# Trunk block: feed-forward, GLA and HGRN mixer, second feed-forward

A Trainium2 kernel in Tile, and a series of changes to it. Each change is traced through the code, then its result is given.

The kernel keeps 288 token columns (256 prompt and 32 sample) in sixteen [128, 288] tiles `x[k]`, and runs a feed-forward layer, a gated linear-attention and HGRN mixer, and a second feed-forward layer. `Weights` streams weight units through three `raw` slots; the scalar engine writes a float32r high part, the vector engine writes the remainder, and `block` issues three matmuls per product into PSUM. Callbacks named `tick` spread other work between the matmuls of a block: `tick0` prepares later rows of `x`, and `tick1` sums squares and, at `k == 9`, computes the per-token scale `rt` and runs the functions queued in `late`. `Border` opens pools for extra weight slots and for `Fill`, which starts the next layer's products early from old `x` and new `y`. Data order comes from dependencies recorded as instructions are traced, while `issue_after` and `order` add scheduling edges on top.

## The inputs

The reference program's inputs, by name, type and shape:

~~~text
x_prompt: float32 [1, 256, 2048]
x_sample: float32 [8, 4, 2048]
state_gla: float32 [1, 8, 4, 128, 256]
state_hgrn: float32 [1, 8, 8, 128, 128]
norm_gains: float32 [1, 6, 2048]
ffn1_w_in: float32 [1, 2048, 11264]
ffn1_w_out: float32 [1, 5632, 2048]
ffn2_w_in: float32 [1, 2048, 11264]
ffn2_w_out: float32 [1, 5632, 2048]
mix_w_in: float32 [1, 2048, 7184]
gla_w_gate_up: float32 [1, 16, 512]
gla_b_gate: float32 [1, 512]
gla_norm: float32 [1, 256]
hgrn_gamma: float32 [1, 1024]
hgrn_norm: float32 [1, 128]
mix_w_out: float32 [1, 2048, 2048]
~~~

## The kernel

This version passes the check below. Parts that the changes do not touch are left out, as marked.

~~~python
import math
from contextlib import ExitStack
import concourse.bass as bass
import concourse.tile as tile
from concourse import mybir
from concourse.masks import make_identity
from concourse._compat import with_exitstack
F32 = mybir.dt.float32
F32R = mybir.dt.float32r
U8 = mybir.dt.uint8
AF = mybir.ActivationFunctionType
ALU = mybir.AluOpType
PSUM = bass.MemoryType.PSUM
P = 128
TP = 256
TS = 32
T = TP + TS
NB = 8
ST = 4
D = 2048
KT = D // P
DFF = 5632
CH = 512
NCH = DFF // CH
EPS = 1e-6
LEVELS = 8
QSCALE = 128.0 ** -0.5
RAW_BUFS = 3
HL_BUFS = 4
SCAN_LAG = 4
X_EARLY = 12
class Weights:
    def __init__(self, tc, rawp, hlp):
        self.tc, self.nc, self.rawp, self.hlp = tc, tc.nc, rawp, hlp
        self.srcs, self.raws, self.parts = [], {}, {}
        self.loaded = self.split = self.used = 0
        self.extra, self.extra_units = None, ()
        self.behind = None
    def begin_extra(self, pool, units):
        self.extra, self.extra_units = pool, units
    def add(self, src):
        self.srcs.append(src)
    def load(self):
        i, src = self.loaded, self.srcs[self.loaded]
        raw = self.rawp.tile([P, 1024], F32, name=f"raw{i}", tag="raw")
        if isinstance(src, list):
            for c, part in src:
                w = part.shape[2]
                self.nc.sync.dma_start(raw.rearrange("p (a b) -> p a b", b=512)[:, :, c:c + w], part)
        else:
            self.nc.sync.dma_start(raw.rearrange("p (a b) -> p a b", b=src.shape[2]), src)
        self.raws[i] = raw
        self.loaded += 1
    def fill(self):
        while self.loaded < min(len(self.srcs), self.split + RAW_BUFS):
            self.load()
    def part(self):
        for _ in self.pieces(1):
            pass
    def pieces(self, n):
        i = self.split
        raw = self.raws.pop(i)
        pool = self.extra if i in self.extra_units else self.hlp
        h = pool.tile([P, 1024], F32R, name=f"wh{i}", tag="wh")
        l = pool.tile([P, 1024], F32R, name=f"wl{i}", tag="wl")
        self.parts[i] = (h, l)
        self.split += 1
        for c in range(0, 1024, 1024 // n):
            c = slice(c, c + 1024 // n)
            i1 = self.nc.scalar.activation(h[:, c], raw[:, c], AF.Copy).ins
            i2 = self.nc.vector.tensor_tensor(l[:, c], raw[:, c], h[:, c].bitcast(F32), op=ALU.subtract).ins
            yield i1, i2
    def room(self):
        more = self.split in self.extra_units
        held = sum((i in self.extra_units) == more for i in range(self.used, self.split))
        return held < (2 if more else HL_BUFS)
    def ahead(self, most=99):
        if self.behind is not None:
            ins, self.behind = self.behind, None
            with self.tc.issue_after(ins):
                self.ahead(most)
            return
        self.fill()
        while self.split < len(self.srcs) and self.room() and most:
            self.part()
            self.fill()
            most -= 1
    def next(self):
        if self.used >= self.split:
            self.ahead()
        p = self.parts.pop(self.used)
        self.used += 1
        return p
@with_exitstack
def trunk_kernel(ctx, tc, x_prompt, x_sample, state_gla, state_hgrn, norm_gains, f1_in, f1_out, f2_in, f2_out,
# ... lines 96 to 98 left out
    V, S, G, PE = nc.vector, nc.scalar, nc.gpsimd, nc.tensor
    const = ctx.enter_context(tc.tile_pool(name="const", bufs=1))
    xpool = ctx.enter_context(tc.tile_pool(name="xpool", bufs=1))
    rawp = ctx.enter_context(tc.tile_pool(name="rawp", bufs=RAW_BUFS))
    hlp = ctx.enter_context(tc.tile_pool(name="hlp", bufs=HL_BUFS))
    mmp = ctx.enter_context(tc.tile_pool(name="mmp", bufs=5, space=PSUM))
    aux = ctx.enter_context(tc.tile_pool(name="aux", bufs=3, space=PSUM))
    sqp = ctx.enter_context(tc.tile_pool(name="sqp", bufs=2))
    colp = ctx.enter_context(tc.tile_pool(name="colp", bufs=2))
# ... lines 108 to 110 left out
    def order(ins, before):
        tc.add_manual_dep(ins, before.name, mybir.DependencyInfo(mybir.DependencyClass.NoSync,
                                                                 mybir.DependencyReason.DATA), reason="act table")
    def act_set(func):
        if cur["set"] != tables[func]:
            ins = S.preload_act_table_set(tables[func]).ins
            for u in cur["users"]:
                order(ins, u)
            cur.update(set=tables[func], load=ins, users=[])
    def act(out, in_, func, **kw):
        act_set(func)
        ins = S.activation(out, in_, func, **kw).ins
        order(ins, cur["load"])
        cur["users"].append(ins)
        return ins
    def mmtile(name):
        return mmp.tile([P, 512], F32, name=name, tag="mm")
    def auxtile(name):
        return aux.tile([P, 512], F32, name=name, tag="aux")
    W = Weights(tc, rawp, hlp)
    def block_units(w, col, k0, nk, width=512):
        per = 1024 // width
        for k in range(k0, k0 + nk, per):
            W.add(w[k * P:(k + per) * P, col:col + width].rearrange("(k p) c -> p k c", p=P))
    def pair_units(w, col0, col1, nk):
        for k in range(0, nk, 2):
            W.add([(256 * i, w[k * P:(k + 2) * P, c:c + 256].rearrange("(k p) c -> p k c", p=P))
                   for i, c in enumerate((col0, col1))])
    def ffn_ops():
        ops = [("in", 0, 1)]
        for c in range(1, NCH - 1):
            ops += [("in", c, 1), ("out", c - 1, 1)]
        return ops + [("in", NCH - 1, 1), ("out", NCH - 2, 2)]
    def ffn_units(w_in, w_out):
        for kind, c, n in ffn_ops():
            if kind == "in":
                block_units(w_in, c * CH, 0, KT)
                block_units(w_in, DFF + c * CH, 0, KT)
            else:
                for o in range(4):
                    block_units(w_out, o * 512, 4 * c, 4 * n)
    HORDER = [("hfq", 0), ("hi", 0), ("hfq", 1), ("hi", 1), ("hfq", 2), ("hfq", 3)]
    def wider(n):
        return {i for i in range(n - 44, n + 4) if i // 2 % 3 == (n + 2) // 2 % 3}
    ffn_units(f1_in[0], f1_out[0])
    mixer_start = len(W.srcs)
    mi = mix_in[0]
    for g in range(2):
# ... lines 159 to 167 left out
    for o in range(4):
        block_units(mix_out[0], o * 512, 0, KT)
    ffn2_start = len(W.srcs)
    ffn_units(f2_in[0], f2_out[0])
    ident = const.tile([P, P], F32, name="ident")
    make_identity(nc, ident)
    onesD = const.tile([P, P], F32, name="onesD")
    G.memset(onesD, 1.0 / D)
    epst = const.tile([P, 1], F32, name="epst")
    G.memset(epst, EPS)
    gate = const.tile([P, 3], F32, name="gate")
    prm = const.tile([P, 111], F32, name="prm")
    hg1 = const.tile([P, 2 * KT], F32, name="hg1")
    lb = const.tile([P, 8], F32, name="lb")
    omlb = const.tile([P, 8], F32, name="omlb")
    AHEAD = 4
    UPDATED = 8
    EARLY = 4
    x = [xpool.tile([P, T], F32, name=f"x{k}") for k in range(KT)]
    y = [xpool.tile([P, T], F32, name=f"y{k}") for k in range(KT)]
    xh = [xpool.tile([P, T], F32R, name=f"xh{k}") for k in range(KT)]
    xl = [xpool.tile([P, T], F32R, name=f"xl{k}") for k in range(KT)]
    rt = xpool.tile([P, T], F32, name="rt")
    rp = xpool.tile([P, T], F32, name="rp")
    acc = xpool.tile([P, T], F32, name="acc")
    def gain(i, k):
        return prm[:, i * KT + k:i * KT + k + 1]
    def split_to(parts, src, col):
        i1 = S.activation(parts[0], src, AF.Copy, scale=col).ins
        i2 = V.scalar_tensor_tensor(parts[1], src, col, parts[0].bitcast(F32), op0=ALU.mult, op1=ALU.subtract).ins
        return i1, i2
    def split_x(gi, k):
        return split_to((xh[k], xl[k]), x[k], gain(gi, k))
    first = ExitStack()
    ldp = first.enter_context(tc.tile_pool(name="ld", bufs=4, side="right"))
    stage = ldp.tile([96, P], F32, name="stage", bufs=1)
    stage2 = ldp.tile([P, P], F32, name="stage2", bufs=1)
    G.memset(stage2, 0.0)
    S.dma_start(stage, norm_gains.rearrange("o g (k p) -> (o g k) p", p=P))
    G.dma_start(stage2[0:4, :], gla_b.rearrange("o (k p) -> (o k) p", p=P))
    G.dma_start(stage2[4:12, :], hgrn_gamma.rearrange("o (k p) -> (o k) p", p=P))
    G.dma_start(stage2[12:14, :], gla_norm.rearrange("o (k p) -> (o k) p", p=P))
    G.dma_start(stage2[14:15, :], hgrn_norm)
    xins = []
    for s in range(4):
        xin = ldp.tile([P, 3, 512], F32, name=f"xin{s}", tag="xin")
        V.memset(xin[:, 2, :], 0.0)
        nc.sync.dma_start(xin[:, 0:2, :], x_prompt[0, :, s * 512:(s + 1) * 512].rearrange("(t p) c -> p t c", p=P))
        nc.sync.dma_start(xin[0:TS, 2, :], x_sample[:, :, s * 512:(s + 1) * 512].rearrange("b t c -> (b t) c"))
        xins.append(xin)
        if s < RAW_BUFS:
            W.load()
    tp = auxtile("tp_prm")
    PE.transpose(tp[:, 0:96], stage, ident[0:96, 0:96])
    V.tensor_copy(prm[:, 0:96], tp[:, 0:96])
    def x_tile(k):
        s, c = k // 4, slice(k % 4 * P, (k % 4 + 1) * P)
        tp = auxtile(f"tp_x{k}")
        for t in range(2):
            PE.transpose(tp[:, t * P:(t + 1) * P], xins[s][:, t, c], ident)
        PE.transpose(tp[:, TP:TP + P], xins[s][:, 2, c], ident)
        if k % 2:
            S.activation(x[k], tp[:, 0:T], AF.Copy)
        else:
            V.tensor_copy(x[k], tp[:, 0:T])
        return split_x(0, k)
    pin = ()
    for k in range(AHEAD):
        if k % 2 == 0:
            unit = W.pieces(2)
        for part in (lambda: x_tile(k), lambda: next(unit)):
            with ExitStack() as es:
                for i in pin:
                    es.enter_context(tc.issue_after(i))
                pin = part()
        if k % 2 == 1:
            W.fill()
    def prm2():
        tp = auxtile("tp_prm2")
        PE.transpose(tp[:, 0:P], stage2, ident)
        V.tensor_copy(prm[:, 96:111], tp[:, 0:15])
    V.tensor_scalar(hg1[:, 0:KT], prm[:, 16:32], 0.5, None, op0=ALU.mult)
    V.tensor_scalar(hg1[:, KT:], prm[:, 80:96], 0.5, None, op0=ALU.mult)
    def lower_bounds():
        gam = prm[:, 100:108]
        V.tensor_tensor(lb, gam, gam, op=ALU.max)
        V.tensor_tensor(lb, gam, lb, op=ALU.subtract)
        act(lb, lb, AF.Exp)
        V.reciprocal(omlb, lb)
        V.tensor_tensor(omlb, lb, omlb, op=ALU.mult)
        V.tensor_tensor(lb, omlb, omlb, op=ALU.subtract)
        V.tensor_scalar(omlb, lb, -1.0, 1.0, op0=ALU.mult, op1=ALU.add)
    def sq_add(src, k, pool=0, late=KT, n=KT):
        sq = acc if k == 0 else sqp.tile([P, T], F32, name="sq", tag="sq")
        if k < late:
            ins = S.activation(sq, src, AF.Square).ins
        else:
            ins = V.tensor_tensor(sq, src, src, op=ALU.mult).ins
        if 0 < k < n:
            (G if k < pool else V).tensor_tensor(acc, acc, sq, op=ALU.add)
        return sq, ins
    def mean_cols(ms, parts, c0, c1, start):
        for i, part in enumerate(parts):
            for t, toks in enumerate(part):
                ins = PE.matmul(ms[:, c0 + t:c0 + t + 1], toks, onesD[:, 0:1], start=start and i + t == 0,
                                stop=i == len(parts) - 1, skip_group_check=True).ins
        rc = colp.tile([P, c1 - c0], F32, name="rc", tag="rc")
        act(rc, ms[:, c0:c1], AF.Sqrt, bias=epst)
        V.reciprocal(rc, rc)
        return rc, ins
    def spread(rc, name):
        ps = auxtile(name)
        for t in range(3):
            eye = ident if t < 2 else ident[:, P - TS:P]
            PE.matmul(ps[:, t * P:min(t * P + P, T)], rc[:, t:t + 1].broadcast_to([P, P]), eye, start=t == 0,
                      stop=True, skip_group_check=True)
        return ps
    def rstd(dst, parts, name):
        ms = auxtile(name)
        for i, part in enumerate(parts):
            PE.matmul(ms[:, 0:T], onesD, part, start=i == 0, stop=i == len(parts) - 1)
        act(dst, ms[:, 0:T], AF.Sqrt, bias=epst)
        return V.reciprocal(dst, dst).ins
    class PreNorm:
        def __init__(self, name, update, ahead):
            self.name, self.update, self.ahead, self.late = name, update, ahead, []
        def tick0(self, k):
            if k + self.ahead < KT:
                self.split = self.update(k + self.ahead)
        def tick1(self, k):
            if k < 8:
                with tc.issue_after(self.split[0]), tc.issue_after(self.split[1]):
                    for j in (2 * k, 2 * k + 1):
                        sq_add(x[j], j)
            if k == 9:
                ins = rstd(rt, (acc,), self.name)
                behind = [G.memset(gate[:, 0:1], 0.0).ins, V.tensor_copy(gate[:, 1:2], epst).ins,
                          S.activation(gate[:, 2:3], epst, AF.Copy).ins]
                with ExitStack() as es:
                    for i in behind:
                        order(i, ins)
                        es.enter_context(tc.issue_after(i))
                    for f in self.late:
                        f()
    class Fill:
        def __init__(self, pool, name, gains, gnext):
            self.gnext, self.name = gnext, name
            self.gains = pool.tile([P, EARLY], F32, name=f"{name}g")
            V.tensor_tensor(self.gains, gains[:, 0:EARLY], prm[:, gnext * KT:gnext * KT + EARLY], op=ALU.mult)
            self.tiles = [[[pool.tile([P, T], F32R, name=f"{name}{n}{p}{k}") for p in "hl"] for k in range(EARLY)]
                          for n in "xy"]
        def old(self):
            for k in range(EARLY):
                split_to(self.tiles[0][k], x[k], gain(self.gnext, k))
        def new(self, k):
            if k < EARLY:
                split_to(self.tiles[1][k], y[k], self.gains[:, k:k + 1])
        def products(self, mm, ps):
            self.ps = auxtile(self.name)
            n = 0
            for dst, parts in ((ps, self.tiles[0]), (self.ps[:, 0:T], self.tiles[1])):
                for k in range(EARLY):
                    for ready in mm(dst, k, parts[k], dst is not ps and k == EARLY - 1):
                        with ExitStack() as es:
                            if n >= 2:
                                es.enter_context(tc.issue_after(self.mean))
                            ready()
                        n += 1
                        if n == 8:
                            self.go()
        def scaled(self):
            self.sum = sqp.tile([P, T], F32, name="fsum", tag="pn")
            S.activation(self.sum, self.ps[:, 0:T], AF.Copy)
            V.tensor_tensor(self.sum, self.sum, self.scale[:, 0:T], op=ALU.mult)
        def total(self, ps):
            V.tensor_tensor(self.sum, self.sum, ps, op=ALU.add)
            return self.sum
    def post_norm(gcol, gnext, lasts, name, fill):
        parts = [[sq[:, c:c + P] for c in (0, P, T - P)] for sq in (acc, *(sq for sq, _ in lasts))]
        rc, fill.mean = mean_cols(auxtile(name), parts, 0, 3, True)
        with tc.issue_after(lasts[-1][1]):
            W.ahead(1)
        def update(k):
            V.tensor_tensor(y[k], y[k], fill.scale[:, 0:T], op=ALU.mult)
            ins = V.scalar_tensor_tensor(x[k], y[k], gcol(k), x[k], op0=ALU.mult, op1=ALU.add).ins
            return *split_x(gnext, k), ins
        def go():
            fill.scale = spread(rc, name + "s")
            for k in range(UPDATED):
                with ExitStack() as es:
                    if k == 1:
                        es.enter_context(tc.issue_after(ins[2]))
                    ins = update(k)
                if k == AHEAD:
                    W.behind = ins[0]
        fill.go = go
        return update
    def block(name, nk, rhs, evac, width=512, tick=None, tail=1, hold=False, most=99, fill=None):
        nf, per = width // P, 1024 // width
        nu = nk // per
        ps = [mmtile(f"{name}_{f}") for f in range(nf)]
        ws = [W.next() for _ in range(EARLY // per)] if fill else []
        def mm3(dst, w, f, k, parts, start, stop):
            c = (k % per) * width + f * P
            yield lambda: PE.matmul(dst, w[0][:, c:c + P], parts[0], start=start, stop=False)
            yield lambda: PE.matmul(dst, w[0][:, c:c + P], parts[1], start=False, stop=False)
            yield lambda: PE.matmul(dst, w[1][:, c:c + P], parts[0], start=False, stop=stop)
        def mm(w, f, k):
            if not fill or f or k >= EARLY:
                for ready in mm3(ps[f][:, 0:T], w, f, k, rhs(k), k == 0, k == nk - 1):
                    ready()
        if fill:
            fill.products(lambda dst, k, parts, stop: mm3(dst, ws[k // per], 0, k, parts, k == 0, stop), ps[0][:, 0:T])
        for u in range(nu - tail):
            w = ws.pop(0) if ws else W.next()
            for k in range(u * per, (u + 1) * per):
                for f in range(nf):
                    mm(w, f, k)
                if tick is not None:
                    tick(k)
            W.ahead(most)
            if fill and u == 5:
                fill.scaled()
        ws = [W.next() for _ in range(tail)]
        for f in range(nf):
            for k in range((nu - tail) * per, nk):
                mm(ws[k // per - (nu - tail)], f, k)
            evac(f, fill.total(ps[f][:, 0:T]) if fill and f == 0 else ps[f][:, 0:T])
        for k in range((nu - tail) * per, nk):
            if tick is not None:
                tick(k)
        if not hold:
            W.ahead()
    def xrhs(k):
        return xh[k], xl[k]
    def ffn(tag, gcol, gnext, pn, before, fill=None):
        final = gnext is None
        border = []
        with ExitStack() as pools:
            fp = pools.enter_context(tc.tile_pool(name=f"ffn{tag}", bufs=2))
            hid, final_tiles = {}, []
            def do_in(c):
                hh = fp.tile([P, 4, T], F32R, name=f"hh{tag}_{c}", tag="hh")
                hl = fp.tile([P, 4, T], F32R, name=f"hl{tag}_{c}", tag="hl")
                hid[c] = (hh, hl)
                gs = []
                def gate(g):
                    def run():
                        V.tensor_tensor(g, g, rt, op=ALU.mult)
                        act(g, g, AF.Silu)
                    return run
                def ev_gate(f, ps):
                    g = fp.tile([P, T], F32, name="g", tag="g", bufs=6)
                    gs.append(g)
                    if c == 0:
                        V.tensor_copy(g, ps)
                        pn.late.append(gate(g))
                    else:
                        V.tensor_tensor(g, ps, rt, op=ALU.mult)
                        act(g, g, AF.Silu)
                def ev_up(f, ps):
                    u = fp.tile([P, T], F32, name="u", tag="u", bufs=3)
                    V.tensor_tensor(u, ps, rt, op=ALU.mult)
                    V.tensor_tensor(u, u, gs[f], op=ALU.mult)
                    S.activation(hh[:, f, :], u, AF.Copy)
                    V.tensor_tensor(hl[:, f, :], u, hh[:, f, :].bitcast(F32), op=ALU.subtract)
                if c == 0:
                    block(f"gate{tag}_0", KT, xrhs, ev_gate, tick=pn.tick0, most=1 if final else 99, fill=fill)
                    before.close()
                    if not final:
                        border.append(Border(mixer_start, hg1, gnext))
                else:
                    block(f"gate{tag}_{c}", KT, xrhs, ev_gate)
                if final and c == 0:
                    last_pool()
                block(f"up{tag}_{c}", KT, xrhs, ev_up, tick=pn.tick1 if c == 0 else None)
            lasts, zs = [], []
            def last_pool():
                zp = pools.enter_context(tc.tile_pool(name="last", bufs=1, side="right", reuse_waits="tile"))
                for n in ("z", "x"):
                    final_tiles.append((zp.tile([P, 2, D], F32, name=f"{n}T"), zp.tile([P, D // 4], F32, name=f"{n}S"),
                                        zp.tile([P, 4, P], F32, name=f"{n}g")))
            def by_token(src, k, dst, _, group):
                tp = auxtile("tp_f")
                for t in range(2):
                    PE.transpose(tp[:, t * P:(t + 1) * P], src[:, t * P:(t + 1) * P], ident)
                S.activation(dst[:, :, k * P:(k + 1) * P], tp[:, 0:TP].rearrange("p (t c) -> p t c", c=P), AF.Copy)
            def samples(j, _, dst, group):
                tp = auxtile("tp_s")
                PE.transpose(tp[:, 0:P], group[:, j, :], ident)
                S.activation(dst[:, j * P:(j + 1) * P], tp[:, 0:P], AF.Copy)
            def do_out(c, n):
                hs = [hid.pop(c + i) for i in range(n)]
                if final:
                    zt, xt = final_tiles
                end = c + n == NCH
                if end:
                    act_set(AF.Sqrt)
                    if not final:
                        border[0].fill.old()
                for o in range(4):
                    def ev(f, ps):
                        k = 4 * o + f
                        if c == 0:
                            S.activation(y[k], ps, AF.Copy)
                        else:
                            V.tensor_tensor(y[k], ps, y[k], op=ALU.add)
                        if end:
                            m = KT - 1 if final else KT - 2
                            sq = sq_add(y[k], k, 0, m - 1, m)
                            if k >= m:
                                lasts.append(sq)
                            if not final:
                                border[0].fill.new(k)
                            else:
                                if k > 1:
                                    by_token(zs.pop(0), k - 2, *zt)
                                z = fp.tile([P, TP], F32, name="z", tag="u", bufs=3)
                                S.activation(z, y[k][:, 0:TP], AF.Copy, scale=gcol(k))
                                S.activation(zt[2][:, f, o * TS:(o + 1) * TS], y[k][:, TP:T], AF.Copy, scale=gcol(k))
                                zs.append(z)
                                if o == 3 and f:
                                    samples(f - 1, *zt)
# ... lines 491 to 503 left out
                def rest(s):
                    if s < 0:
                        by_token(zs.pop(0), KT - 2, *zt)
                        by_token(zs.pop(0), KT - 1, *zt)
                        samples(3, *zt)
                    elif 4 * s >= X_EARLY:
                        for k in range(4 * s, 4 * s + 4):
                            by_token(x[k], k, *xt)
# ... lines 512 to 514 left out
    def finish(last, rest, zt, xt):
# ... lines 516 to 519 left out
        for sq in (acc, last):
            r = sqp.tile([P, 4, TS], F32, name="sq4", tag="pn")
# ... lines 522 to 525 left out
        def add(z, x, t):
            V.scalar_tensor_tensor(z, z, rc[:, t:t + 1] if t < 2 else rcs, x, op0=ALU.mult, op1=ALU.add)
# ... lines 528 to 538 left out
    def mixer(pn, border):
        with ExitStack() as mx:
            gp = mx.enter_context(tc.tile_pool(name="gp", bufs=2))
            cst = mx.enter_context(tc.tile_pool(name="cst", bufs=1))
            tmp = mx.enter_context(tc.tile_pool(name="tmp", bufs=2))
            sp = []
            def scan_pool():
                border.pools.close()
                sp.append(mx.enter_context(tc.tile_pool(name="scan", bufs=2, side="right", reuse_waits="tile")))
                for i in range(2):
                    its2.append(sp[0].tile([P, 256], F32, name=f"it{i}", bufs=1))
                    vs32.append(sp[0].tile([P, 512], F32, name=f"vs{i}", bufs=1))
                    qm.append(sp[0].tile([P, 9 * 64], F32R, name=f"qm{i}", bufs=1))
            ones = {dv: cst.tile([P, P], F32R, name=f"ones{dv}") for dv in (256, 128)}
            mk = cst.tile([P, 576], U8, name="mk")
            bmask = cst.tile([96, NB], F32, name="bmask")
            sel = cst.tile([P, TS], F32, name="sel")
            its2, vs32, qm = [], [], []
            aw, alr = y[KT - 2:], y[KT - 3]
            ahl = gp.tile([P, 32 * KT + 96], F32R, name="ahl", tag="V")
            Dg = cst.tile([P, 2, 2, P], F32, name="Dg")
            Ds = cst.tile([P, 2, TS], F32, name="Ds")
            Dflat = Dg.rearrange("p i a c -> p (i a) c")
            def setup():
                mi32 = sp[0].tile([P, 576], mybir.dt.int32, name="mi32", tag="E", bufs=3)
                bm32 = tmp.tile([96, NB], mybir.dt.int32, name="bm32", tag="qs")
                araw = tmp.tile([P, KT, 16], F32, name="araw", tag="ls")
# ... lines 566 to 588 left out
            pn.late.append(setup)
            def halves(t, h, right):
                v = t[:, :, 0:T if h <= 2 else TP].rearrange("p a (n two k) -> p a n two k", two=2, k=h)
                return v[:, :, :, 1 if right else 0, :]
            def group_tiles(nm):
                return {n: gp.tile([P, 2, T], F32, name=f"{n}_{nm}", tag=n) for n in ("q", "k", "pre")}
            def by_token(tp, src, src3):
                for t in range(2):
                    PE.transpose(tp[:, t * P:(t + 1) * P], src[:, t * P:(t + 1) * P], ident)
                PE.transpose(tp[0:96, TP:TP + P], src3, ident)
            def stack(dst, tp, low):
                S.activation(dst, tp[0:96, TP:TP + P], AF.Copy)
                r = slice(low, low + TS)
                V.tensor_tensor(dst[r, :], tp[r, TP:TP + P], dst[r, :].bitcast(F32), op=ALU.subtract)
            def vtiles(nm):
                vs32.append(vs32.pop(0))
                return (gp.tile([P, 2, 512], F32, name=f"V{nm}", tag="V"), vs32[-1],
                        gp.tile([96, 512], F32R, name=f"Vs{nm}", tag="Vs"))
            def ev_v(Vt, V32, Vs):
                def ev(f, ps):
                    vt = tmp.tile([P, TP + 96], F32, name="vt", tag="vt")
# ... lines 610 to 620 left out
            def log_sigmoid(out, z):
                e = tmp.tile([P, T], F32, name="ls", tag="ls")
                S.activation(e, z, AF.Abs)
                act(e, e, AF.Exp, scale=-1.0)
                act(e, e, AF.Ln, bias=1.0)
                V.scalar_tensor_tensor(out, z, 0.0, e, op0=ALU.min, op1=ALU.subtract)
            def scan(d, Vt, V32, Vs, gla, ytile0, s0, sp_out, ss_out):
# ... lines 628 to 632 left out
                suf = sp[0].tile([P, 2, T], F32, name="suf", tag="suf", bufs=1)
                X = rp[:, 0:2 * P].rearrange("p (a c) -> p a c", c=P)
                loads = [(a, b0) for a in range(2) for b0 in range(0, NB, nb)]
                states = {}
                def load_state():
                    if loads:
                        a, b0 = loads.pop(0)
                        t = sp[0].tile([P, nb, dv], F32, name="s0", tag="s0", bufs=4)
                        nc.sync.dma_start(t, s0[b0:b0 + nb, a].rearrange("b p v -> p b v"))
                        states[a, b0] = t
                def own():
                    ps = auxtile("sc_d")
                    for i in range(2):
                        for a in range(2):
                            c = (i * 2 + a) * P
                            PE.matmul(ps[:, c:c + P], k[:, a, i * P:(i + 1) * P], q[:, a, i * P:(i + 1) * P],
                                      start=c == 0, stop=True, skip_group_check=True)
                    return ps
                def own_put(ps):
                    V.copy_predicated(Dflat, mk[:, 448:576].unsqueeze(1).broadcast_to([P, 4, P]),
                                      ps.rearrange("p (a c) -> p a c", c=P))
                def decay(lv):
                    h = 1 << lv
                    E = sp[0].tile([P, 2, T], F32, name=f"E{lv}", tag="E", bufs=3)
# ... lines 657 to 663 left out
                def sums(lv):
                    h = 1 << lv
                    def tot(right):
                        v = halves(pre, h, right)
                        return v[:, :, :, h - 1:h].broadcast_to(v.shape)
# ... lines 669 to 674 left out
                def score(lv, E):
                    h = 1 << lv
                    L = E if lv > 0 else k
# ... lines 678 to 740 left out
                E = sp[0].tile([P, 2, T], F32, name="Ee", tag="E", bufs=3)
# ... lines 742 to 747 left out
                qs = tmp.tile([P, 2, TS], F32, name="qs", tag="qs")
# ... lines 749 to 759 left out
                def key_t(a):
                    tp = auxtile("tp_k")
                    by_token(tp, E[:, a, :], E3[:, a].rearrange("p n t -> p (n t)"))
                    return tp
                def key_e(a, tp):
                    kd = sp[0].tile([P, 2, P], F32, name="kd", tag="kd")
                    ks = sp[0].tile([96, P], F32R, name="ks", tag="ks")
                    V.tensor_copy(kd, tp[:, 0:TP].rearrange("p (t c) -> p t c", c=P))
                    stack(ks, tp, 2 * TS)
                    kds[a] = kd, ks
                def apart(a, b0):
                    src = kds[a][1] if gla else Vs[:, a * P:(a + 1) * P]
                    bd = sp[0].tile([96, nb, P], F32R, name="bd", tag="bd")
                    V.tensor_tensor(bd, src.bitcast(F32).unsqueeze(1).broadcast_to([96, nb, P]),
                                    bmask[:, b0:b0 + nb].unsqueeze(2).broadcast_to([96, nb, P]), op=ALU.mult)
                    bds[a, b0] = bd
# ... lines 776 to 788 left out
                def final(a):
                    kd, vc = kds[a][0], Vt[:, :, a * dv:(a + 1) * dv]
                    ps = auxtile("st")
                    for t in range(2):
                        PE.matmul(ps[:, 0:dv], kd[:, t, :], vc[:, t, :], start=t == 0, stop=t == 1)
                    st = tmp.tile([P, dv], F32, name="st", tag="st")
                    S.activation(st, ps[:, 0:dv], AF.Copy)
                    G.dma_start(sp_out[a], st)
                def halve(a, b0):
                    load_state()
                    s = states[a, b0]
                    for i in range(2):
                        hl = sp[0].tile([P, 512], F32R, name="hl", tag="hl")
# ... lines 802 to 827 left out
                def inter_a(a):
                    ss = pos[a][1]
                    its[a] = it = its2[a]
                    S.activation(it[0:2 * TS, 0:dv], ss[0:2 * TS, 0:dv], AF.Copy)
                    if not gla:
                        V.tensor_tensor(it[0:2 * TS, 0:dv], it[0:2 * TS, 0:dv], ss[0:2 * TS, dv:2 * dv], op=ALU.add)
                def inter_b(a):
                    for j in range(nv):
                        c0 = TP + j * TS
                        PE.matmul(pos[a][1][:, c0:c0 + TS], its[a][:, j * P:(j + 1) * P], sel, start=False, stop=True,
                                  skip_group_check=True)
                def norm_a(a):
                    for j in range(nv):
# ... lines 841 to 843 left out
                        sq = sqp.tile([P, T], F32, name="hsq", tag="sq")
# ... lines 845 to 848 left out
                    h = sqp.tile([P, T], F32R, name="nh", tag="pn")
                    l = sqp.tile([P, T], F32R, name="nl", tag="pn")
# ... lines 851 to 853 left out
                def norm_b(a):
                    mss[a] = auxtile("hms")
                    for j in range(2):
                        PE.matmul(mss[a][:, 0:T], ones[dv], sqs[a][j], start=j == 0, stop=j == 1)
                def norm_c(a):
                    r0 = tmp.tile([P, T], F32, name="r0", tag="lsg")
                    r1 = tmp.tile([P, T], F32, name="r1", tag="ls")
                    m = tmp.tile([P, T], F32, name="hm", tag="mx")
# ... lines 862 to 903 left out
            gens, later = [], []
            def tick(k=None):
                due = list(later)
                step(k)
                for f in due:
                    f.pop(0)()
                    if not f:
                        later.remove(f)
# ... lines 912 to 920 left out
            def written(i):
                while gens and gens[0][0] <= i or later and i == 9:
                    tick()
            def ev_gla(d, first):
                def ev(f, ps):
                    dst = d["q"][:, f, :] if f < 2 else d["k"][:, f - 2, :]
                    scale = QSCALE if f < 2 else 1.0
                    if first:
                        V.tensor_copy(dst, ps)
                        pn.late.append(lambda: V.scalar_tensor_tensor(dst, dst, scale, rt, op0=ALU.mult, op1=ALU.mult))
                    else:
                        V.scalar_tensor_tensor(dst, ps, scale, rt, op0=ALU.mult, op1=ALU.mult)
                return ev
            def a_lr():
                ps = mmtile("a_lr")
                for k in range(KT):
                    for i, m in enumerate(xrhs(k)):
                        PE.matmul(ps[:, 0:T], ahl[:, 32 * k:32 * k + P], m, start=k + i == 0, stop=k + i == KT)
                V.tensor_tensor(alr[0:32, :], ps[0:32, 0:T], rt[0:32, :], op=ALU.mult)
            def gla_decay(d, g):
                for f in range(2):
                    a = 2 * g + f
                    zp = auxtile("zp")
                    PE.matmul(zp[:, 0:T], aw[g][:, f * P:(f + 1) * P], alr, start=True, stop=True)
                    z = tmp.tile([P, T], F32, name="z", tag="z")
                    V.tensor_scalar(z, zp[:, 0:T], prm[:, 96 + a:97 + a], None, op0=ALU.add)
                    log_sigmoid(d["pre"][:, f, :], z)
            def ev_hgrn(d, g):
                def ev(f, ps):
                    z = tmp.tile([P, T], F32, name="z", tag="z")
                    ls = tmp.tile([P, T], F32, name="lsg", tag="lsg")
# ... lines 952 to 958 left out
                    m = tmp.tile([P, T], F32, name="mx", tag="mx")
# ... lines 960 to 986 left out
            for kind, g in HORDER:
# ... lines 988 to 995 left out
                for j in list(ds):
                    if j // 2 in vts:
                        c = slice((j % 2) * 256, (j % 2 + 1) * 256)
                        vt, v32, vs = vts[j // 2]
                        gens.append((2 + j, scan(ds.pop(j), vt[:, :, c], v32[:, c], vs[:, c], False, 8 + 2 * j,
                                                 state_hgrn[0][:, 2 * j:2 * j + 2], shp[0, 0, 2 * j:2 * j + 2],
                                                 shs[0][:, 2 * j:2 * j + 2]), kind == "hfq"))
            def ev_gate(n):
                def ev(f, ps):
                    t = 4 * n + f
                    z = tmp.tile([P, T], F32, name="z", tag="z")
                    V.tensor_tensor(z, ps, rt, op=ALU.mult)
                    if n < 2:
                        s = tmp.tile([P, T], F32, name="lsg", tag="lsg")
# ... lines 1010 to 1017 left out
            def split_y(t):
                S.activation(xh[t], y[t], AF.Copy)
                V.tensor_tensor(xl[t], y[t], xh[t].bitcast(F32), op=ALU.subtract)
            def tick_silu(k):
                if k == 13:
                    written(9)
                    act_set(AF.Silu)
                else:
                    tick(k)
            def tick_last(k):
                if k < 12:
                    split_y(k)
            for n in range(4):
                block(f"gate{n}", KT, xrhs, ev_gate(n), tick=(tick, tick, tick_silu, tick_last)[n])
            for t in range(12, KT):
                split_y(t)
            act_set(AF.Sqrt)
        lasts = []
        border = Border(ffn2_start, prm[:, 3 * KT:], 4)
        border.fill.old()
        for o in range(4):
            def ev(f, ps):
                k = 4 * o + f
                S.activation(y[k], ps, AF.Copy)
                sq = sq_add(y[k], k, 0, KT - 2, KT - 2)
                border.fill.new(k)
                if k >= KT - 2:
                    lasts.append(sq)
            block(f"mo{o}", KT, xrhs, ev, tail=2 if o == 3 else 1, hold=o == 3)
        return post_norm(lambda k: gain(3, k), 4, lasts, "postm", border.fill), border
    class Border:
        def __init__(self, n, gains, gnext):
            self.pools = ExitStack()
            W.begin_extra(self.pools.enter_context(tc.tile_pool(name=f"hx{gnext}", bufs=2, side="right")), wider(n))
            self.fill = Fill(self.pools.enter_context(tc.tile_pool(name=f"fl{gnext}", bufs=1, side="right")),
                             f"fill{gnext}", gains, gnext)
    pn = PreNorm("pre1", x_tile, AHEAD)
    pn.late.append(prm2)
    u, border = ffn(1, lambda k: hg1[:, k:k + 1], 2, pn, first)
    u, border = mixer(PreNorm("pre2", u, UPDATED), border)
    ffn(2, lambda k: hg1[:, KT + k:KT + k + 1], None, PreNorm("pre3", u, UPDATED), border.pools, border.fill)
_INS = ["x_prompt", "x_sample", "state_gla", "state_hgrn", "norm_gains", "ffn1_w_in", "ffn1_w_out", "ffn2_w_in",
        "ffn2_w_out", "mix_w_in", "gla_w_gate_up", "gla_b_gate", "gla_norm", "hgrn_gamma", "hgrn_norm", "mix_w_out"]
_OUTS = [(1, 256, 2048), (8, 4, 2048), (1, 1, 4, 128, 256), (1, 1, 8, 128, 128), (1, 8, 4, 128, 256),
         (1, 8, 8, 128, 128)]
def _masks():
    import numpy as np
    m = np.zeros((128, 584), np.int32)
    s = np.arange(128)[:, None]
    for lv in range(7):
        t = np.array([t for t in range(128) if (t >> lv) & 1])[None, :]
        m[:, lv * 64:(lv + 1) * 64] = (s >> lv) == (t >> lv) - 1
    m[:, 448:576] = np.eye(128)
    m[0:96, 576:] = (s[0:96] % 32 >> 2) == np.arange(8)[None, :]
    return m
def kernel(**inputs):
    import numpy as _np
    import concourse.bacc as _bacc
    import concourse.tile as _tile
    from concourse import mybir as _mybir
    from concourse.bass_utils import run_bass_kernel_spmd as _run
    nc = _bacc.Bacc("TRN2", target_bir_lowering=False, num_devices=1)
    arrays, args = {}, []
    for name in _INS + ["masks"]:
        a = _masks() if name == "masks" else _np.ascontiguousarray(inputs[name])
        arrays[f"in_{name}_dram"] = a
        args.append(nc.dram_tensor(f"in_{name}_dram", a.shape, _mybir.dt.from_np(a.dtype), kind="ExternalInput").ap())
    for i, shape in enumerate(_OUTS):
        args.append(nc.dram_tensor(f"out_{i}_dram", shape, _mybir.dt.float32, kind="ExternalOutput").ap())
    with _tile.TileContext(nc) as tc:
        trunk_kernel(tc, *args)
    r = _run(nc, [arrays], core_ids=[0])
    return tuple(r.results[0][f"out_{i}_dram"] for i in range(len(_OUTS)))
~~~

## The check

Each version is built for the chip and then run in the instruction-level simulator with its race detector on. The run must end, and the outputs must be finite and agree with the reference within bounds. A version can fail by a data race (a PSUM bank conflict among them), a semaphore race, a deadlock, NaN or inf, wrong values, a read of memory that it has not written, or a refusal by the build. The simulator fills memory that was never written with NaN and refuses most reads of bytes that still belong to an earlier tile. Tile gives a tile its slot at its first write; tiles of one tag take their slots in the order in which the code first writes them, while other ready work may be reordered; a deadlock over slots is found when the kernel is built.

## Change 1, to the kernel above

~~~diff
--- before.py
+++ after.py
@@ -28,6 +28,7 @@
 RAW_BUFS = 3
 HL_BUFS = 4
 SCAN_LAG = 4
+WARM = 7
 X_EARLY = 12
 class Weights:
     def __init__(self, tc, rawp, hlp):
@@ -51,6 +52,13 @@
             self.nc.sync.dma_start(raw.rearrange("p (a b) -> p a b", b=src.shape[2]), src)
         self.raws[i] = raw
         self.loaded += 1
+    def load_row(self, k):
+        if k == 0:
+            self.raws[self.loaded] = self.rawp.tile([P, 1024], F32, name=f"raw{self.loaded}", tag="raw")
+        w = self.srcs[self.loaded].shape[2]
+        self.nc.sync.dma_start(self.raws[self.loaded][:, k * w:(k + 1) * w], self.srcs[self.loaded][:, k, :])
+        if (k + 1) * w == 1024:
+            self.loaded += 1
     def fill(self):
         while self.loaded < min(len(self.srcs), self.split + RAW_BUFS):
             self.load()
@@ -180,6 +188,7 @@
     hg1 = const.tile([P, 2 * KT], F32, name="hg1")
     lb = const.tile([P, 8], F32, name="lb")
     omlb = const.tile([P, 8], F32, name="omlb")
+    FIRST = 2
     AHEAD = 4
     UPDATED = 8
     EARLY = 4
@@ -199,7 +208,7 @@
     def split_x(gi, k):
         return split_to((xh[k], xl[k]), x[k], gain(gi, k))
     first = ExitStack()
-    ldp = first.enter_context(tc.tile_pool(name="ld", bufs=4, side="right"))
+    ldp = first.enter_context(tc.tile_pool(name="ld", bufs=8, side="right"))
     stage = ldp.tile([96, P], F32, name="stage", bufs=1)
     stage2 = ldp.tile([P, P], F32, name="stage2", bufs=1)
     G.memset(stage2, 0.0)
@@ -208,46 +217,67 @@
     G.dma_start(stage2[4:12, :], hgrn_gamma.rearrange("o (k p) -> (o k) p", p=P))
     G.dma_start(stage2[12:14, :], gla_norm.rearrange("o (k p) -> (o k) p", p=P))
     G.dma_start(stage2[14:15, :], hgrn_norm)
+    warm = auxtile("warm")
+    for _ in range(WARM):
+        PE.matmul(warm[:, 0:P], onesD, onesD, start=True, stop=True)
     xins = []
-    for s in range(4):
-        xin = ldp.tile([P, 3, 512], F32, name=f"xin{s}", tag="xin")
+    def load_x(j):
+        xin = ldp.tile([P, 3, TP], F32, name=f"xin{j}", tag="xin")
         V.memset(xin[:, 2, :], 0.0)
-        nc.sync.dma_start(xin[:, 0:2, :], x_prompt[0, :, s * 512:(s + 1) * 512].rearrange("(t p) c -> p t c", p=P))
-        nc.sync.dma_start(xin[0:TS, 2, :], x_sample[:, :, s * 512:(s + 1) * 512].rearrange("b t c -> (b t) c"))
+        c = slice(j * TP, (j + 1) * TP)
+        nc.sync.dma_start(xin[:, 0:2, :], x_prompt[0, :, c].rearrange("(t p) c -> p t c", p=P))
+        nc.sync.dma_start(xin[0:TS, 2, :], x_sample[:, :, c].rearrange("b t c -> (b t) c"))
         xins.append(xin)
-        if s < RAW_BUFS:
-            W.load()
+    load_x(0)
+    W.load_row(0)
+    W.load_row(1)
+    load_x(1)
+    W.load()
+    load_x(2)
+    W.load()
+    load_x(3)
+    load_x(4)
     tp = auxtile("tp_prm")
     PE.transpose(tp[:, 0:96], stage, ident[0:96, 0:96])
     V.tensor_copy(prm[:, 0:96], tp[:, 0:96])
     def x_tile(k):
-        s, c = k // 4, slice(k % 4 * P, (k % 4 + 1) * P)
+        xin, c = xins[k // 2], slice(k % 2 * P, (k % 2 + 1) * P)
         tp = auxtile(f"tp_x{k}")
         for t in range(2):
-            PE.transpose(tp[:, t * P:(t + 1) * P], xins[s][:, t, c], ident)
-        PE.transpose(tp[:, TP:TP + P], xins[s][:, 2, c], ident)
-        if k % 2:
-            S.activation(x[k], tp[:, 0:T], AF.Copy)
-        else:
-            V.tensor_copy(x[k], tp[:, 0:T])
-        return split_x(0, k)
-    pin = ()
-    for k in range(AHEAD):
-        if k % 2 == 0:
-            unit = W.pieces(2)
-        for part in (lambda: x_tile(k), lambda: next(unit)):
-            with ExitStack() as es:
-                for i in pin:
-                    es.enter_context(tc.issue_after(i))
-                pin = part()
+            PE.transpose(tp[:, t * P:(t + 1) * P], xin[:, t, c], ident)
+        PE.transpose(tp[:, TP:TP + P], xin[:, 2, c], ident)
+        ins = split_to((xh[k], xl[k]), tp[:, 0:T], gain(0, k))
+        with tc.issue_after(ins[0]), tc.issue_after(ins[1]):
+            if k % 2:
+                S.activation(x[k], tp[:, 0:T], AF.Copy)
+            else:
+                V.tensor_copy(x[k], tp[:, 0:T])
+        return ins
+    unit = []
+    def x_first(k):
+        ins = x_tile(k)
+        if k < 4:
+            if k % 2 == 0:
+                unit.append(W.pieces(2))
+            with tc.issue_after(ins[0]), tc.issue_after(ins[1]):
+                ins = next(unit[-1])
         if k % 2 == 1:
+            if k >= 5:
+                with tc.issue_after(ins[0]), tc.issue_after(ins[1]):
+                    W.ahead(1)
             W.fill()
+            if k // 2 + 5 < KT // 2:
+                load_x(k // 2 + 5)
+        return ins
+    for k in range(FIRST):
+        ins = x_first(k)
+    with tc.issue_after(ins[1]):
+        V.tensor_scalar(hg1[:, 0:KT], prm[:, 16:32], 0.5, None, op0=ALU.mult)
+        V.tensor_scalar(hg1[:, KT:], prm[:, 80:96], 0.5, None, op0=ALU.mult)
     def prm2():
         tp = auxtile("tp_prm2")
         PE.transpose(tp[:, 0:P], stage2, ident)
         V.tensor_copy(prm[:, 96:111], tp[:, 0:15])
-    V.tensor_scalar(hg1[:, 0:KT], prm[:, 16:32], 0.5, None, op0=ALU.mult)
-    V.tensor_scalar(hg1[:, KT:], prm[:, 80:96], 0.5, None, op0=ALU.mult)
     def lower_bounds():
         gam = prm[:, 100:108]
         V.tensor_tensor(lb, gam, gam, op=ALU.max)
@@ -292,8 +322,8 @@
         def __init__(self, name, update, ahead):
             self.name, self.update, self.ahead, self.late = name, update, ahead, []
         def tick0(self, k):
-            if k + self.ahead < KT:
-                self.split = self.update(k + self.ahead)
+            for j in range(k + self.ahead, min(KT, k + self.ahead + 1)):
+                self.split = self.update(j)
         def tick1(self, k):
             if k < 8:
                 with tc.issue_after(self.split[0]), tc.issue_after(self.split[1]):
@@ -432,7 +462,7 @@
                     S.activation(hh[:, f, :], u, AF.Copy)
                     V.tensor_tensor(hl[:, f, :], u, hh[:, f, :].bitcast(F32), op=ALU.subtract)
                 if c == 0:
-                    block(f"gate{tag}_0", KT, xrhs, ev_gate, tick=pn.tick0, most=1 if final else 99, fill=fill)
+                    block(f"gate{tag}_0", KT, xrhs, ev_gate, tick=pn.tick0, most=1 if final else 0, fill=fill)
                     before.close()
                     if not final:
                         border.append(Border(mixer_start, hg1, gnext))
@@ -1051,7 +1081,7 @@
             W.begin_extra(self.pools.enter_context(tc.tile_pool(name=f"hx{gnext}", bufs=2, side="right")), wider(n))
             self.fill = Fill(self.pools.enter_context(tc.tile_pool(name=f"fl{gnext}", bufs=1, side="right")),
                              f"fill{gnext}", gains, gnext)
-    pn = PreNorm("pre1", x_tile, AHEAD)
+    pn = PreNorm("pre1", x_first, FIRST)
     pn.late.append(prm2)
     u, border = ffn(1, lambda k: hg1[:, k:k + 1], 2, pn, first)
     u, border = mixer(PreNorm("pre2", u, UPDATED), border)
~~~

The change reworks the start: `xin` holds 256 columns, the splits read PSUM directly, onesD matmuls run first, and `x_first` paces input loads and weight splits. Two things are to be checked: whether `x_first` has split each weight unit before `W.next()` in the first gate block takes it, and whether `xins[k // 2]` is loaded with the right columns, in a free slot, before `x_tile(k)` reads it.

`PreNorm("pre1", x_first, FIRST)` runs `x_first(k + 2)` at tick `k`, for k up to 13. The `FIRST` loop calls `next(unit[-1])` twice and splits both halves of unit 0; ticks 0 and 1 do the same for unit 1. From `k >= 5` each odd call runs `W.ahead(1)`, so ticks 3, 5, 7, 9, 11 and 13 split units 2 to 7. At each of those calls `used` equals `split`, so `held` is 0 and `room()` allows it. Every `W.next()` of the first gate block, taking unit u, therefore finds `split` at u + 1.

`load_x` runs for 0 to 4 in the setup and for 5, 6 and 7 at k = 1, 3, 5; at k = 7 the index is 8 and the test fails. `xins[j]` is chunk j, columns from 256j, and half `k % 2` starts at 128k. Eight tiles meet `bufs=8`, so no slot is reused, and chunk 5 is first needed at k = 10.

`hg1` is written right after the `FIRST` loop, ahead of `Border`. The subtracting split reads one PSUM tensor, `tp`.

Verdict: it passes the check.

Result: the version passed the check.

## Change 2, to the kernel above

~~~diff
--- before.py
+++ after.py
@@ -180,6 +180,7 @@
     hg1 = const.tile([P, 2 * KT], F32, name="hg1")
     lb = const.tile([P, 8], F32, name="lb")
     omlb = const.tile([P, 8], F32, name="omlb")
+    FIRST = 2
     AHEAD = 4
     UPDATED = 8
     EARLY = 4
@@ -246,8 +247,8 @@
         tp = auxtile("tp_prm2")
         PE.transpose(tp[:, 0:P], stage2, ident)
         V.tensor_copy(prm[:, 96:111], tp[:, 0:15])
-    V.tensor_scalar(hg1[:, 0:KT], prm[:, 16:32], 0.5, None, op0=ALU.mult)
-    V.tensor_scalar(hg1[:, KT:], prm[:, 80:96], 0.5, None, op0=ALU.mult)
+        V.tensor_scalar(hg1[:, 0:KT], prm[:, 16:32], 0.5, None, op0=ALU.mult)
+        V.tensor_scalar(hg1[:, KT:], prm[:, 80:96], 0.5, None, op0=ALU.mult)
     def lower_bounds():
         gam = prm[:, 100:108]
         V.tensor_tensor(lb, gam, gam, op=ALU.max)
~~~

The change adds the constant `FIRST` and moves the two multiplies that fill `hg1` from the straight-line setup into `prm2`, which is called through `pn.late`. Two things are to be checked: whether both halves of `hg1` are written before every instruction that reads them, `Fill.__init__` included, and whether the columns of `prm` that the multiplies read are filled when `prm2` runs.

The two `V.tensor_scalar` lines are the writers of `hg1`, and they now run only when `prm2` is called. `pn.late.append(prm2)` leaves that call to `PreNorm.tick1`, which walks `self.late` at `k == 9`. For `c == 0`, `do_in` traces the gate block with `tick0`, then `before.close()`, then `border.append(Border(mixer_start, hg1, gnext))`, and only then the up block that carries `tick=pn.tick1 if c == 0 else None`.

With `gnext` equal to 2 the `Border` line runs, and `Fill.__init__` emits `V.tensor_tensor(self.gains, gains[:, 0:EARLY], ...)`, a read of `hg1[:, 0:4]`. Nothing has written those columns. The multiplies traced later are recorded as writes after that read, so scheduling cannot lift them above it.

The source columns are in order: `V.tensor_copy(prm[:, 0:96], tp[:, 0:96])` in the setup fills 16:32 and 80:96, and `FIRST` is used by no line. The values to halve exist, but `Fill` consumes `hg1` while it is still unwritten memory.

Verdict: it reads memory that it has not written, or goes out of bounds.

Result: the version read memory that it had not written, or went out of bounds.

~~~text
RuntimeError: Attempt to read data for sbuf tensor hg1_90 (id: 11) accessed memory that's uninitialized
~~~

## Change 3, on top of change 1

~~~diff
--- before.py
+++ after.py
@@ -270,14 +270,13 @@
                 load_x(k // 2 + 5)
         return ins
     for k in range(FIRST):
-        ins = x_first(k)
-    with tc.issue_after(ins[1]):
-        V.tensor_scalar(hg1[:, 0:KT], prm[:, 16:32], 0.5, None, op0=ALU.mult)
-        V.tensor_scalar(hg1[:, KT:], prm[:, 80:96], 0.5, None, op0=ALU.mult)
+        x_first(k)
     def prm2():
         tp = auxtile("tp_prm2")
         PE.transpose(tp[:, 0:P], stage2, ident)
         V.tensor_copy(prm[:, 96:111], tp[:, 0:15])
+        V.tensor_scalar(hg1[:, 0:KT], prm[:, 16:32], 0.5, None, op0=ALU.mult)
+        V.tensor_scalar(hg1[:, KT:], prm[:, 80:96], 0.5, None, op0=ALU.mult)
     def lower_bounds():
         gam = prm[:, 100:108]
         V.tensor_tensor(lb, gam, gam, op=ALU.max)
~~~

The change moves the two multiplies that fill `hg1` from after the `FIRST` loop into `prm2` and drops their `issue_after(ins[1])`. Two things are to be checked: whether `hg1` is written before `Border` passes it to `Fill` and before any other read, and whether no later instruction depends on the order that `issue_after(ins[1])` gave.

`Border(mixer_start, hg1, gnext)` is built in `do_in(0)`, between `block(f"gate{tag}_0", ...)` and `block(f"up{tag}_{c}", ...)`. Its `Fill.__init__` multiplies `gains[:, 0:EARLY]`, that is `hg1[:, 0:4]`, by columns of `prm`. The multiplies that fill `hg1` sit in `prm2`, which is an entry of `pn.late`. That list is run by `tick1` at `k == 9`, and `tick1` is the callback of the up block. The trace order is thus gate block, read of `hg1`, up block up to tick 9, write of `hg1`. No line before the gate block writes the tile any more, and a write traced after a read is held behind it.

The dropped `issue_after(ins[1])` only placed the two multiplies behind the vector half of a weight split. It gave no other instruction an edge, and the outer `ins` has no further reader, so that place is harmless.

The first place decides: the vector engine reads four columns of `hg1` that have never been filled.

Verdict: it reads memory that it has not written, or goes out of bounds.

Result: the version read memory that it had not written, or went out of bounds.

~~~text
RuntimeError: Attempt to read data for sbuf tensor hg1_90 (id: 11) accessed memory that's uninitialized
~~~

## Change 4, on top of change 1

~~~diff
--- before.py
+++ after.py
@@ -223,7 +223,7 @@
     xins = []
     def load_x(j):
         xin = ldp.tile([P, 3, TP], F32, name=f"xin{j}", tag="xin")
-        V.memset(xin[:, 2, :], 0.0)
+        (V if j == 0 else G).memset(xin[:, 2, :], 0.0)
         c = slice(j * TP, (j + 1) * TP)
         nc.sync.dma_start(xin[:, 0:2, :], x_prompt[0, :, c].rearrange("(t p) c -> p t c", p=P))
         nc.sync.dma_start(xin[0:TS, 2, :], x_sample[:, :, c].rearrange("b t c -> (b t) c"))
@@ -278,6 +278,8 @@
         tp = auxtile("tp_prm2")
         PE.transpose(tp[:, 0:P], stage2, ident)
         V.tensor_copy(prm[:, 96:111], tp[:, 0:15])
+        V.tensor_scalar(hg1[:, 0:KT], prm[:, 16:32], 0.5, None, op0=ALU.mult)
+        V.tensor_scalar(hg1[:, KT:], prm[:, 80:96], 0.5, None, op0=ALU.mult)
     def lower_bounds():
         gam = prm[:, 100:108]
         V.tensor_tensor(lb, gam, gam, op=ALU.max)
~~~

The change moves the `xin` memsets after the first from the vector engine to GPSIMD, and repeats in `prm2` the two multiplies that fill `hg1`. Two things are to be checked: whether each `xin[:, 2, :]` memset finishes before the DMA into its first `TS` partitions, and whether every reader of `hg1`, before or after the repeated writes, gets the halved gains.

`load_x` traces the memset of `xin[:, 2, :]` before `nc.sync.dma_start(xin[0:TS, 2, :], ...)`. Both write partitions 0 to 31 of that row, so the overlap is recorded as write after write, and the DMA waits for GPSIMD through a semaphore. The Trainium skill's GPSIMD Engine Reference says that an instruction's completion means its writes have landed in SBUF on all eight cores. The transposes in `x_tile` read the row and depend on both writers. `xin` lies in SBUF, which GPSIMD can write.

The first pair of multiplies still follows the `FIRST` loop, ahead of the gate block. `Fill.__init__` reads `hg1[:, 0:4]` between that block and the up block, so it finds halved gains. `prm2` runs at tick 9 of the up block and writes `hg1` again from `prm[:, 16:32]` and `prm[:, 80:96]`; its own copy touches only `prm[:, 96:111]`, so the values are the same. The rewrite is ordered after the `Fill` read, and later `gcol(k)` readers are ordered after the rewrite.

Verdict: it passes the check.

Result: the version passed the check.

## Change 5, on top of change 1

~~~diff
--- before.py
+++ after.py
@@ -266,18 +266,17 @@
                 with tc.issue_after(ins[0]), tc.issue_after(ins[1]):
                     W.ahead(1)
             W.fill()
-            if k // 2 + 5 < KT // 2:
-                load_x(k // 2 + 5)
+            if k // 2 + 4 < KT // 2:
+                load_x(k // 2 + 4)
         return ins
     for k in range(FIRST):
-        ins = x_first(k)
-    with tc.issue_after(ins[1]):
-        V.tensor_scalar(hg1[:, 0:KT], prm[:, 16:32], 0.5, None, op0=ALU.mult)
-        V.tensor_scalar(hg1[:, KT:], prm[:, 80:96], 0.5, None, op0=ALU.mult)
+        x_first(k)
     def prm2():
         tp = auxtile("tp_prm2")
         PE.transpose(tp[:, 0:P], stage2, ident)
         V.tensor_copy(prm[:, 96:111], tp[:, 0:15])
+        V.tensor_scalar(hg1[:, 0:KT], prm[:, 16:32], 0.5, None, op0=ALU.mult)
+        V.tensor_scalar(hg1[:, KT:], prm[:, 80:96], 0.5, None, op0=ALU.mult)
     def lower_bounds():
         gam = prm[:, 100:108]
         V.tensor_tensor(lb, gam, gam, op=ALU.max)
~~~

The change makes `x_first` load chunk `k // 2 + 4` instead of `k // 2 + 5`, and moves the `hg1` multiplies into `prm2` without their `issue_after`. Two things are to be checked: whether `xins[k // 2]` holds chunk `k // 2` of the input for every `x_tile(k)`, and whether `hg1` is written before `Fill.__init__` reads it.

The setup already calls `load_x` for 0 to 4, and each call appends one entry. With `k // 2 + 4`, `x_first(1)` loads chunk 4 again, so `xins[5]` holds chunk 4; k = 3 and 5 put chunks 5 and 6 into `xins[6]` and `xins[7]`, and k = 7 puts chunk 7 into a ninth entry that no `x_tile` reads. Rows 10 to 15 of `x` thus come from columns 256 too low. This is a fault, but the data are written and finite, so it would show only when outputs are compared after the run.

The `hg1` multiplies now wait in `prm2`, which `tick1` calls from `pn.late` at `k == 9` of the up block. `do_in(0)` traces `border.append(Border(mixer_start, hg1, gnext))` before that block, and `Fill.__init__` reads `hg1[:, 0:4]` there. No earlier line writes `hg1`, and the later writes are ordered behind the read. That read of unfilled memory stops the run before any output is compared.

Verdict: it reads memory that it has not written, or goes out of bounds.

Result: the version read memory that it had not written, or went out of bounds.

~~~text
RuntimeError: Attempt to read data for sbuf tensor hg1_90 (id: 11) accessed memory that's uninitialized
~~~
